# A change to a kernel

A Trainium2 kernel in raw Bass. Each change is traced through the code before it is run; then its result is given, and at the end why.

## The inputs

From the reference program:

~~~python
D_MODEL = 1024
BATCH = 1
SEQ = 256
DEPTH = 2
M_HEADS = 4
M_HEAD_DIM = 256
M_WIDTH = M_HEADS * M_HEAD_DIM
M_CHUNK = 128
CONV_WIDTH = 5
ATT_SLOTS = 8
ATT_HEAD_DIM = 64
ATT_PATTERNS = ((128, 1), (512, 4), (2048, 16))
N_PATTERNS = 3
ATT_HEADS = ATT_SLOTS * N_PATTERNS
ATT_WIDTH = ATT_HEADS * ATT_HEAD_DIM
ATT_OUT = ATT_SLOTS * ATT_HEAD_DIM
D_FF = -(-8 * D_MODEL // (3 * 256)) * 256
DN_ALPHA = (2 * DEPTH) ** 0.25
DN_BETA = (8 * DEPTH) ** -0.25
LN_EPS = 1e-5
NEG = -1e30
IN_SECTIONS = (2 * M_WIDTH, M_WIDTH, M_WIDTH, 4 * M_HEADS, 3 * ATT_WIDTH, 2 * D_MODEL)
N_IN = sum(IN_SECTIONS)
SSM_HEAD_DIM = 64
SSM_HEADS = D_MODEL // SSM_HEAD_DIM
SSM_WIDTH = SSM_HEADS * SSM_HEAD_DIM
SSM_GROUPS = 2
SSM_STATE = 128
SSM_CONV = 7
SSM_CHUNK = 128
ATTN_HEAD_DIM = 64
ATTN_HEADS = D_MODEL // ATTN_HEAD_DIM
ATTN_KV_HEADS = ATTN_HEADS // 4
ATTN_WIDTH = ATTN_HEADS * ATTN_HEAD_DIM
KV_WIDTH = ATTN_KV_HEADS * ATTN_HEAD_DIM
WINDOW = 128
ATTN_BLOCK = 128
def setup_inputs(seed=0):
    out = dict(first_inputs(seed))
    for name, value in second_inputs(seed + 1).items():
        if name != "x":
            out[name + "_2"] = value
    return out
def setup_inputs(seed=0):
    import zlib
    import numpy as np
    out = dict(_drawn_inputs(seed))
    spreads = {}
    factors = {'conv_w': 3.649,
     'conv_b': 64.0,
     'gn_w': 32.603,
     'b_ada': 3.549,
     'conv_b_2': 3.745,
     'attn_sink_2': 8.0,
     'ffn_conv_b_2': 8.0}
    for name, (base, spread) in spreads.items():
        noise = np.random.default_rng([zlib.crc32(name.encode()), seed]).standard_normal(out[name].shape)
        drawn = base * np.exp(spread * noise) if base else spread * noise
        out[name] = __import__('jax').numpy.asarray(drawn.astype(out[name].dtype))
    for name, factor in factors.items():
        out[name] = (out[name] * factor).astype(out[name].dtype)
    return out
~~~

## The kernel

This version passes the check below. Parts that the changes do not touch are left out, as marked.

~~~python
from contextlib import ExitStack
import math
import numpy as np
import concourse.bass as bass
from concourse import mybir
F32 = mybir.dt.float32
F32R = mybir.dt.float32r
ACT = mybir.ActivationFunctionType
ALU = mybir.AluOpType
AX = mybir.AxisListType.X
P = 128
T = 256
TT = T // P
D = 1024
KT = D // P
# ... lines 16 to 37 left out
BANKS = 4
# ... lines 39 to 41 left out
V_CB = V_CW + TAPS1 * 2 * KT
V_GN = V_CB + 2 * KT
V_LN1G, V_LN1B, V_LN2G, V_LN2B = (V_GN + KT * n for n in range(1, 5))
V_QS = V_LN2B + KT
# ... lines 46 to 50 left out
def due(chunks, step):
    def until(n):
        return n + (AHEAD - 1 if chunks[n][0] in PROMPT else AHEAD) if n >= 0 else AHEAD - 1
    n = chunks.index(step)
# ... lines 55 to 67 left out
def plan_first():
# ... lines 69 to 76 left out
    plan = [("u", 0)]
    for i in range(8):
        plan += [("qk", i)] + [("gate", 0)] * (i == 0) + [("gate_rows", 0)] * (i == 5) + [plain[i], ("qk_silu", i)]
        plan += [("h", i)] * (i < 4) + [("gate_send", 0)] * (i == 3)
# ... lines 81 to 84 left out
    plan += interleave(heads, ada[:KT])
# ... lines 86 to 95 left out
    plan += interleave(att, ada[KT:3 * KT // 2])
    plan += [("wa", 0), ("wa", 1), ("wb", 0), ("wb", 1), ("wa", 2), ("wa", 3)]
    plan += [("wo", i) for i in range(4)] + [("ln", 0), ("u", 1)]
    for i in range(FP + 1):
        if i < FP:
            plan += [("w1", i), ("w3", i)] + [("h", 4)] * (i == 0)
        if i >= 1:
            plan += [("w2", i - 1)]
        if i < 4:
            plan += [ada[3 * KT // 2 + i]]
        if 2 <= i < 2 + KT:
            plan += [("ada_next", i - 2)]
    return plan + [("ln", 1)]
PROMPT = ("o", "gbr", "xbc", "ak2", "av2", "aq2", "z", "wo2")
# ... lines 110 to 124 left out
def first_block(nc, ctx, A, hT, k):
    def sb(name, shape, dtype=F32):
        return ctx.enter_context(nc.sbuf_tensor(name, shape, dtype))
    def sem(name):
        return ctx.enter_context(nc.semaphore(name))
    ones_d, ident, eps, one = k["ones_d"], k["ident"], k["eps"], k["one"]
    vsum = k["vsum"]
    PB, MB = k["PB"], k["MB"]
# ... lines 133 to 151 left out
    scale = column("head_scale", [P, TT, 2], 128)
# ... lines 153 to 164 left out
    ctx.enter_context(nc.sbuf_tensor("area1", [P, (106 * KB + 512 + area - nc.sbuf_base) // 4], F32))
    def place(name, shape, at, dtype=F32):
        shift = 0 if at < 60 else 128 if name.startswith("uP") else 512 if at >= 76 else 0
        return nc.alloc_sbuf_tensor_at(name, shape, dtype, offset=area + at * KB + shift)
# ... lines 169 to 194 left out
    S = place("S", [P, 2, 2, 2 * T], 76)
# ... lines 196 to 204 left out
    sth = [cth, cacc]
    s_landed = [sem(f"weights_landed{i}") for i in range(RING)]
    s_used = sem("weights_used")
# ... lines 208 to 281 left out
    NB = [MB, PB]
    def local(step):
        kind, N = step
# ... lines 285 to 291 left out
        return (kind, N) in HELD1 or kind == "wa" and N % 4 == 3
# ... lines 293 to 295 left out
    def done(step):
        return 2 * MAIN1.index(step) + 2
    def turn(step):
        return ROTATED1.index(step) % BANKS
    def taken(step):
        kind, N, l, i = local(step)
# ... lines 302 to 306 left out
    def rests(step, half):
        return 2 * MAIN1.index(step) + half + 1
    def raw_half(step, half):
        return raw[:, CHUNKS1.index(step) % RING, half * HALF:(half + 1) * HALF]
    def part(w, step, half):
        return w[:, MAIN1.index(step) % SPLIT, half * HALF:(half + 1) * HALF]
    def subtract(eng, step, half):
        eng.wait_ge(s_hi, 2 * MAIN1.index(step) + half + 1)
# ... lines 315 to 322 left out
    def await_raw(sp, c):
        last = CHUNKS1[c]
        if last[0] in MODULATION:
            sp.wait_ge(s_ada, ADAS.index(last) + 1)
# ... lines 327 to 346 left out
    k.update(place=place, cen=cen, sq=sq, rstd=rstd, lnv=lnv, fold=fold, vecs=vecs, zc=zc, await_raw=await_raw,
             load_raw=load_raw, load_gates=load_gates, round_first=round_first, rest_first=rest_first,
             modulations=(s_ada, len(ADAS)), products=(s_used, 2 * len(MAIN1)), last_var=(s_var, 2 * DEPTH),
             wgates=(wgate, wgate_hi, wgate_lo), s_scaled=s_scaled, rstd1=rstd, turned=(s_hm, MH * DEPTH))
# ... lines 351 to 365 left out
    def tensor(pe):
# ... lines 367 to 369 left out
        def bank(step):
            n = ROTATED1.index(step)
            if n >= BANKS:
                pe.wait_ge(*taken(ROTATED1[n - BANKS]))
            return PB[n % BANKS]
# ... lines 375 to 389 left out
        def project_first(step, x, ready, idle=0):
# ... lines 391 to 393 left out
            slot = MAIN1.index(step) % SPLIT
# ... lines 395 to 403 left out
        def project_tokens(step, x):
            out = bank(step)
            split(step, 1)
            slot = MAIN1.index(step) % SPLIT
# ... lines 408 to 608 left out
    def scalar(act):
# ... lines 610 to 617 left out
        def round_weights(n, halves=(0, 1)):
# ... lines 619 to 621 left out
            c = CHUNKS1.index(step)
            act.wait_ge(s_landed[c % RING], 16 * (c // RING + 1))
            for half in halves:
# ... lines 625 to 627 left out
        for step in PLAN1:
# ... lines 629 to 649 left out
            elif kind == "gate_rows":
# ... lines 651 to 654 left out
                link(act.activation(lsg[:], lsg[:], ACT.Exp, scale=-1.0))
                act.activation(lsg[:], lsg[:], ACT.Ln, bias=one[0:MH, :]).then_inc(s_lsg, 1)
            elif kind == "qk":
# ... lines 658 to 660 left out
                for half in range(2):
                    tile = 2 * i + half
                    act.activation(sth[i % 2][:, half, :], PB[b][:, half * T:(half + 1) * T], ACT.Identity,
                                   scale=conv_w(l, pad, tile), bias=vecs[:, l, V_CB + tile:V_CB + tile + 1])
                act.activation(zc[:, i % 2, :, pad:pad + T], PB[b][:].rearrange("p (a t) -> p a t", a=2),
                               ACT.Copy).then_inc(s_zc, 1)
            elif kind == "qk_silu":
                act.wait_ge(s_cacc, N + 1)
                act.activation(qkT[:, 2 * i:2 * i + 2, :], sth[i % 2][:], ACT.Silu).then_inc(s_qk, 1)
# ... lines 670 to 673 left out
            elif kind == "v":
                b = result(step)
                for tt in range(TT):
                    ins = act.activation(vM[:, tt, i * T:(i + 1) * T], PB[b][:, tt * T:(tt + 1) * T], ACT.Copy,
                                         accum_out=vsum[:, tt, i, 1:2])
                ins.then_inc(s_v, 1)
            elif kind in ("aq", "ak", "av"):
                b = result(step)
                n = {"aq": 0, "ak": 6, "av": 12}[kind] + i
                if kind == "av":
                    act.activation(vA[:, :, i * T:(i + 1) * T], PB[b][:].rearrange("p (a t) -> p a t", a=2),
                                   ACT.Copy).then_inc(s_qkv, 1)
                else:
                    for half in range(2):
                        dst = qkA[:, 2 * n + half, :].rearrange("p (j a b) -> p j a b", j=2, b=2)
                        src = regrouped(PB[b][:, half * T:(half + 1) * T])
                        scale = vecs[:, l, V_QS + 2 * n + half:V_QS + 2 * n + half + 1] if kind == "aq" else 1.0
                        ins = act.activation(dst, src, ACT.Identity, scale=scale)
# ... lines 692 to 700 left out
            elif kind == "ml_centre":
# ... lines 702 to 706 left out
                link(act.activation(lnq[:], spread[:], ACT.Ln, scale=1.0 / MD, bias=eps[:, 0:1]))
                link(act.activation(inv[:], lnq[:], ACT.Exp, scale=-0.5))
                for tt in range(TT):
                    ins = act.activation(htok[:, N % 2, tt, :], htok[:, N % 2, tt, :], ACT.Copy,
                                         scale=inv[:, tt:tt + 1])
                ins.then_inc(s_mw, 1)
            elif kind == "ml_turn":
                act.wait_ge(s_mt, N + 1)
                act.activation(hm[:, 2 * i:2 * i + 2, :], PB[turn(step)][:].rearrange("p (a t) -> p a t", a=2),
                               ACT.Copy).then_inc(s_hm, 1)
            elif kind in ("o_take", "gbr_take"):
# ... lines 718 to 723 left out
                act.activation(sth[n % 2][:], PB[b][:].rearrange("p (a t) -> p a t", a=2), ACT.Tanh,
                               scale=0.5).then_inc(s_tho, 1)
            elif kind == "hm_out":
                act.wait_ge(s_hp, N + 1)
                for kt in (2 * i, 2 * i + 1):
                    ins = act.activation(hm_hi[:, kt, :], hm[:, kt, :], ACT.Copy, scale=vecs[:, l, V_GN + kt:V_GN + kt + 1])
# ... lines 730 to 742 left out
            elif kind == "att_e":
                b = i % 2
                act.wait_ge(s_am, N + 1)
                link(act.activation(nmx[:, b, :], mx[:, b, :], ACT.Copy, scale=-1.0))
# ... lines 747 to 750 left out
            elif kind == "ln":
# ... lines 752 to 763 left out
                act.activation(rstd[:], lnv[:], ACT.Exp, scale=-0.5).then_inc(s_rstd, 1)
# ... lines 765 to 776 left out
            elif kind == "w1":
# ... lines 778 to 780 left out
                act.activation(sth[i % 2][:], PB[b][:].rearrange("p (a t) -> p a t", a=2), ACT.Silu)\
                   .then_inc(s_th, 1)
    def vector(dve):
# ... lines 784 to 791 left out
        def modulate(step):
            kind, N, l, i = local(step)
            n, c = ADAS.index(step) + 1, CHUNKS1.index(step)
            dve.wait_ge(s_landed[c % RING], 16 * (c // RING + 1))
            at, to = (V_ADA, mod) if kind == "ada" else (V_NEXT, mod1)
            for half in range(2):
                w = raw_half(step, half)
                dve.tensor_tensor_reduce(out=w, in0=w, in1=k["cact"][:], scale=1.0, scalar=0.0, op0=ALU.mult,
# ... lines 800 to 804 left out
        def rest_weights(n, halves=(0, 1)):
            if n < len(MAIN1):
                first = CHUNKS1.index(MAIN1[n - 1]) + 1 if n else 0
                for c in range(first, CHUNKS1.index(MAIN1[n])) if 1 in halves else ():
                    modulate(CHUNKS1[c])
                for half in halves:
                    subtract(dve, MAIN1[n], half)
        def halves(ap):
            return ap.rearrange("p (a t) -> p a t", a=2)
# ... lines 814 to 820 left out
        for step in PLAN1:
# ... lines 822 to 879 left out
            elif kind == "qk":
                dve.wait_ge(s_zc, N + 1)
                conv = sth[i % 2]
# ... lines 883 to 914 left out
            elif kind == "ml_centre":
# ... lines 916 to 919 left out
                sums = PB[turn(("ml_values", N))][:, 0:TT * 4].rearrange("p (a d c) -> p a d c", a=TT, d=2)
                link(dve.scalar_tensor_tensor(out=scale[:], in0=sums[:, :, :, 0], scalar=-1.0, in1=ecol[:, :, :, i],
                                              op0=ALU.mult, op1=ALU.max))
                link(dve.tensor_tensor(scale[:], scale[:], sums[:, :, :, 0], ALU.max))
                link(dve.reciprocal(scale[:], scale[:]))
                dve.scalar_tensor_tensor(out=means[:], in0=sums[:, :, :, 1], scalar=1.0 / MD, in1=scale[:],
# ... lines 926 to 928 left out
                for tt in range(TT):
                    dve.wait_ge(s_mv, 2 * N + tt + 1)
                    ins = dve.tensor_scalar(htok[:, N % 2, tt, :], MB[2 + tt][:, MD:2 * MD], scale[:, tt, 1:2],
# ... lines 932 to 936 left out
                for tt in range(TT):
                    ins = dve.scalar_tensor_tensor(out=htok[:, N % 2, tt, :], in0=MB[2 + tt][:, 0:MD],
                                                   scalar=scale[:, tt, 0:1], in1=htok[:, N % 2, tt, :],
# ... lines 940 to 943 left out
            elif kind in ("o_take", "gbr_take"):
                n = i if kind == "o_take" else 4 + i
                dve.wait_ge(s_tho, 12 * l + n + 1)
                th = sth[n % 2]
# ... lines 948 to 962 left out
            elif kind == "att_s":
# ... lines 964 to 968 left out
                for odd in range(2):
                    for g in range(NPAT):
                        at, width = (0, T) if g == 0 else (T + (g - 1) * P, P)
                        table = j * T if g == 0 else 2 * T + (g - 1) * P
                        ins = dve.tensor_tensor_reduce(
                            out=S[:, b, odd, at:at + width], in0=MB[odd][:, at:at + width],
                            in1=dist[:, table:table + width], scale=slope(g, 2 * pair + odd), scalar=NEG,
# ... lines 976 to 991 left out
            elif kind == "wa" and i < 2:
                b = result(step)
                dve.tensor_tensor(mix[:, 2 * i:2 * i + 2, :], halves(PB[b][:]), gab[:, 2 * i:2 * i + 2, :],
                                  ALU.mult).then_inc(s_mix, 1)
            elif kind == "wb" and i == 0:
                dve.wait_ge(s_used, done(step))
                dve.wait_ge(s_mix, 6 * l + 2)
                for n in range(2):
                    f = 2 * n
                    link(dve.tensor_tensor(sth[n][:], halves(MB[n][:]), gab[:, KT + f:KT + f + 2, :], ALU.mult))
                    ins = dve.tensor_tensor(mix[:, f:f + 2, :], mix[:, f:f + 2, :], sth[n][:], ALU.add)
# ... lines 1003 to 1007 left out
            elif kind == "wb":
                dve.wait_ge(s_used, done(step))
                for n in range(2):
                    f = 4 + 2 * n
                    ins = dve.tensor_tensor(mix[:, f:f + 2, :], halves(MB[2 + n][:]), gab[:, KT + f:KT + f + 2, :], ALU.mult)
                ins.then_inc(s_mix, 1)
                dve.wait_ge(s_mix, 6 * l + 4)
            elif kind == "wa":
                b = result(step)
                pair = slice(2 * i, 2 * i + 2)
                link(dve.tensor_tensor(sth[i % 2][:], halves(PB[b][:]), gab[:, pair, :], ALU.mult))
                dve.tensor_tensor(mix[:, pair, :], mix[:, pair, :], sth[i % 2][:], ALU.add).then_inc(s_mix, 1)
# ... lines 1020 to 1026 left out
            elif kind == "wo":
                b = result(step)
                for half in range(2):
                    kt = 2 * i + half
                    dve.scalar_tensor_tensor(out=hT[:, kt, :], in0=PB[b][:, half * T:(half + 1) * T],
# ... lines 1032 to 1067 left out
            elif kind == "w3":
                b = result(step)
                dve.wait_ge(s_th, N + 1)
                if N:
                    dve.wait_ge(s_hidh, N)
                dve.tensor_tensor(hf[:], sth[i % 2][:], halves(PB[b][:]), ALU.mult).then_inc(s_hf, 1)
                dve.wait_ge(s_hf, N + 1)
                dve.wait_ge(s_hidh, N + 1)
                dve.tensor_tensor(hid_lo[:, 2 * i:2 * i + 2, :], hf[:], hid_hi[:, 2 * i:2 * i + 2, :].bitcast(F32),
                                  ALU.subtract).then_inc(s_hid, 1)
                dve.wait_ge(s_hid, N + 1)
    def gpsimd(pool):
        pool.wait_ge(k["s_rowd"], 16)
        for l in range(DEPTH):
            pool.wait_ge(s_u, 16 * l + 8)
            for to, x in ((uP_hi, u_hi), (uP_lo, u_lo)):
                for kt in range(KT):
                    ins = pool.tensor_copy(to[:, kt, :].rearrange("p (j a b) -> p j a b", j=2, b=2),
                                           regrouped(x[:, kt, :]))
            ins.then_inc(s_uP, 1)
    return {"sync": sync, "tensor": tensor, "scalar": scalar, "vector": vector, "gpsimd": gpsimd}
SH, SP, SG, SN = 16, 64, 2, 128
TAPS2, TAPS_FF = 7, 3
XBC = 12
AH, KV = 16, 4
WINDOW = 128
BUCKETS, MAX_DIST = 32, 128
RMS_EPS = 1e-6
V2_N1 = 0
V2_CW = V2_N1 + KT
V2_CB = V2_CW + TAPS2 * XBC
V2_D = V2_CB + XBC
V2_SN = V2_D + KT
V2_N2 = V2_SN + KT
V2_FW = V2_N2 + KT
V2_FB = V2_FW + TAPS_FF * FT
V2_SINK = V2_FB + FT
# ... lines 1105 to 1111 stand in the diff
COUNT2 = {"rms": 2, "dt": 1, "dt_rows": 1, "xbc": XBC // 2, "dt_columns": 1, "cb": 1, "ak2": 1, "av2": 1, "aq2": 4, "z": 4,
          "x_turn": 4, "ssd_decay": SH, "ssd_weights": SH, "ssd_values": SH // 2, "ssd_gate": SH // 2, "group_norm": 2, "att2_s": PAIRS, "att2_e": PAIRS, "att2_p": PAIRS, "att2_t": PAIRS, "att2_v": PAIRS, "wo2": 8, "wo2_rest": 8, "wo2_tail": 8, "wo2_rest_tail": 8,
# ... lines 1114 to 1120 stand in the diff
    plan += [("group_norm", "Gg".index(word)) if word in "Gg" else (kinds[word[0]], int(word[1:])) for word in SSD + ATT2]
    plan += [("rms", 1)]
    for i in range(FP + 1):
        if i < FP:
            plan += [("wg", i), ("wu", i)]
# ... lines 1126 to 1131 stand in the diff
MAIN2 = [s for s in CHUNKS2 if s[0] != "xbc" and s not in [("wg", FP * l) for l in range(DEPTH)]]
HELD2 = [("wd", FP * l + FP - 1) for l in range(DEPTH - 1)]
ROTATED2 = [s for s in PLAN2 if s[0] in WEIGHTED2 and s[0] not in ("wo2", "wd") or s[0] in ("group_norm", "rms") and s[1] % 2 == 0]
ROTATED2.append(("rms", 2 * DEPTH))
RAW0 = len(CHUNKS1) % RING
ENDS = {"hi": 2 * len(MAIN1), "lo_dve": 2 * len(MAIN1), "used": 2 * len(MAIN1), "u": 16 * DEPTH, "uf": 16 * DEPTH,
        "uh": 16 * DEPTH, "hid": DEPTH * FP, "hidh": DEPTH * FP, "hf": DEPTH * FP, "th": DEPTH * FP, "zc": 8 * DEPTH,
        "cacc": 8 * DEPTH, "asc": 2 * SLOTS * DEPTH, "am": SLOTS * DEPTH, "ae": SLOTS * DEPTH, "an": SLOTS * DEPTH, "at": 2 * SLOTS * DEPTH, "pt": 2 * SLOTS * DEPTH, "av": 2 * SLOTS * DEPTH,
        "o": SLOTS * DEPTH, "oh": SLOTS * DEPTH, "var": 2 * DEPTH, "rstd": 2 * DEPTH, "small": 32, "one": DEPTH,
        "gw_hi": DEPTH, "gw_lo": DEPTH, "pre": 16 * DEPTH}
XBC_ORDER = [i for kind, i in plan_second() if kind == "xbc"]
def slot2(c):
    return (c + RAW0) % RING
def landed2(c):
    return 16 * ((len(CHUNKS1) + c) // RING + 1)
def second_block(nc, ctx, A, hT, k):
    def sb(name, shape, dtype=F32):
        at = free[0]
        free[0] = at + -(-4 * math.prod(shape[1:]) // 32) * 32
        return nc.alloc_sbuf_tensor_at(name, shape, dtype, offset=at)
    def parked(name, shape):
        at = spare[0]
        spare[0] = at + -(-4 * math.prod(shape[1:]) // 32) * 32
        return nc.alloc_sbuf_tensor_at(name, shape, F32, offset=at)
    def sem(name):
        return ctx.enter_context(nc.semaphore(name))
    ones_d, ones_g, ident, eps, one = k["ones_d"], k["ones_m"], k["ident"], k["eps2"], k["one"]
    free, spare = [k["base"]], [k["cact_at"]]
    PB, MB = k["PB"], k["MB"]
    raw, w_hi, w_lo, u_hi, u_lo, weights_at = (k[n] for n in ("raw", "w_hi", "w_lo", "u_hi", "u_lo", "weights_at"))
    vec = parked("vec2", [P, DEPTH, V2_END])
    wdt = parked("wdt", [P, DEPTH, KT, 2 * SH])
    alog = parked("alog", [SH, DEPTH, 2])
    bdt = parked("bdt", [2 * SH, DEPTH])
    final = parked("final_weight", [P, KT])
    rstd = sb("rstd2", [P, T])
    lnv = sb("lnv2", [P, T])
    pad, padf = TAPS2 // 2, TAPS_FF // 2
    zc = sb("zc2", [P, 2, 2, T + 2 * pad])
    zf = sb("zf", [P, 2, 2, T + 2 * padf])
    cacc = sb("cacc2", [P, 2, T])
    cth = sb("cth2", [P, 2, T])
    aexp = sb("aexp", [SH, 2])
    cols = nc.alloc_sbuf_tensor_at("cols", [P, 2, TT, 2, SH], F32, offset=k["ones1_at"])
    band = sb("band", [P, AH, 3 * P])
    mx = sb("mx2", [P, ABUF, 2, 2])
    nmx = sb("nmx2", [P, ABUF, 2, 2])
    es = sb("es", [P, ABUF, 2, 2])
    den = sb("den2", [P, ABUF, 2, 2])
    sel_r = sb("sel_r", [3 * SH, SH], F32R)
    area = behind(weights_at, free[0], 64)
    def place(name, shape, at, dtype=F32):
        return nc.alloc_sbuf_tensor_at(name, shape, dtype, offset=area + at * KB)
    xbc = place("xbc", [P, XBC, T], 0)
    xtok = [place("xtok_fwd", [P, TT, D], 12), place("xtok_bwd", [P, TT, D], 26)]
    cbm = place("cbm", [P, SG, 3 * T], 20)
    tri = place("tri", [P, 3 * T], 74)
    W = place("W2", [P, WBUF, 3 * T], 37)
    dtr = place("dtr", [SH, 2, T], 43)
    spl = place("spl", [SH, 2, T], 45)
    dflat = place("dt_flat", [2 * SH, T], 45)
    acum = place("acum", [SH, 2, T], 47)
    one16 = place("one16", [SH, T], 49)
    decay = place("decay", [3 * SH, 2, T], 34, F32R)
    ac_hi, ac_lo = decay[0:SH], decay[2 * SH:3 * SH]
    yT = place("yT", [P, KT, T], 50)
    zs = place("zs", [P, KT, T], 58)
    qT = place("qT2", [P, KT, T], 66)
    kT = place("kT2", [P, KV, T], 74)
    vA = place("vA2", [P, TT, KV * 64], 78)
    sq = place("sq2", [P, KT, T], 0)
    grs = place("grs", [P, SG, T], 8)
    y_hi = place("y_hi", [P, KT, T], 58, F32R)
    y_lo = place("y_lo", [P, KT, T], 50, F32R)
    o_hi = place("o2_hi", [P, KT, T], 26, F32R)
    o_lo = place("o2_lo", [P, KT, T], 34, F32R)
    S = place("S2", [P, ABUF, 2, 2, T], 12)
    PT = place("PT2", [P, 2, 4, P], 42)
    sqn = place("sqn", [P, KT, T], 0)
    uf = place("uf", [P, KT, T], 58)
    uw = place("u_unscaled", [P, KT, T], 66)
    hid_hi = place("hid2_hi", [P, FT, T], 0, F32R)
    hid_lo = place("hid2_lo", [P, FT, T], 22, F32R)
    hf = place("hf2", [P, 2, T], 44)
    sems = k["sems"]
    (s_hi, s_lo_dve, s_used, s_u, s_uf, s_uh, s_hid, s_hidh, s_hf, s_th, s_zc, s_cacc, s_asc, s_am, s_ae, s_an,
     s_at, s_pt, s_av, s_o, s_oh, s_var, s_rstd, s_small, s_landed, s_dve, s_act, s_one16, s_dw_hi, s_dw_lo, s_x) = (
        sems[n] for n in ("s_hi", "s_lo_dve", "s_used", "s_u", "s_uf", "s_uh", "s_hid", "s_hidh", "s_hf", "s_th",
        "s_zc", "s_cacc", "s_asc", "s_am", "s_ae", "s_an", "s_at", "s_pt", "s_av", "s_o", "s_oh", "s_var",
        "s_rstd", "s_small", "s_landed", "s_dve", "s_act", "s_one", "s_gw_hi", "s_gw_lo", "s_pre"))
    s_const = sem("constants2_ready")
    s_yf = sem("ssd_norm_float_ready")
    s_yh = sem("ssd_norm_rounded")
    s_bandd = sem("bias_band_landed")
    s_tri = sem("triangle_landed")
    s_sq = sem("rms_squares_ready")
    s_sq0 = sem("first_rms_squares_ready")
    s_uw = sem("unscaled_u_ready")
    s_ahead = sem("first_chunk_scaled")
    s_sum0 = sem("first_rms_input_ready")
    s_bank = sem("output2_bank_done")
    s_dt = sem("dt_projected")
    s_dtb = sem("dt_biased")
    s_dtd = sem("dt_rows_landed")
    s_sp = sem("softplus_part_ready")
    s_ac = sem("decay_rows_ready")
    s_ach = sem("decay_rows_rounded")
    s_acl = sem("decay_rows_rest")
    s_colt = sem("decay_columns_turned")
    s_col = sem("decay_columns_ready")
    s_xbc = sem("conv2_ready")
    s_cb = sem("cb_done")
    s_cbm = sem("cb_masked")
    s_xt = sem("x_turned")
    s_xtok = sem("x_tokens_ready")
    s_bc = sem("decay_spread")
    s_ex = sem("decay_exponents_ready")
    s_ee = sem("decay_exps_ready")
    s_w = sem("ssd_weights_ready")
    s_y = sem("ssd_values_done")
    s_yT = sem("ssd_output_ready")
    s_zth = sem("z_tanh_ready")
    s_zs = sem("z_silu_ready")
    s_yg = sem("ssd_gated")
    s_ysq = sem("ssd_squares_ready")
    s_yvar = sem("ssd_mean_done")
    s_yrs = sem("ssd_rstd_ready")
    s_yn = sem("ssd_normalised")
    s_k = sem("keys_ready")
    s_v = sem("values_ready")
    s_q = sem("queries_ready")
    s_zf = sem("ff_conv_input_ready")
    s_fc = sem("ff_conv_sum_ready")
    sth = [cth, cacc]
    PIECES = [(0, 0, 0, T), (0, 1, P, T), (1, 0, 0, P), (1, 1, 0, T)]
    PLACE = [0, T, T + P, 2 * T]
    def local(step):
        kind, N = step
        return kind, N, *divmod(N, COUNT2[kind])
    def held(l, i):
        return [CHUNKS2.index(("wu", FP * l))] if i == 1 else ()
    def rounded_at(step):
        later = [("wu", FP * l) for l in range(DEPTH)]
# ... lines 1275 to 1281 stand in the diff
        return 2 * CHUNKS2.index(step) + 2
    def rests(step, half):
        return 2 * MAIN2.index(step) + half + 1
    def raw_half(step, half):
        return raw[:, slot2(CHUNKS2.index(step)), half * HALF:(half + 1) * HALF]
    def part(w, step, half):
        return w[:, MAIN2.index(step) % SPLIT, half * HALF:(half + 1) * HALF]
    def subtract(eng, step, half):
        eng.wait_ge(s_hi, ENDS["hi"] + 2 * MAIN2.index(step) + half + 1)
        eng.tensor_tensor(part(w_lo, step, half), raw_half(step, half), part(w_hi, step, half).bitcast(F32),
                          ALU.subtract).then_inc(s_lo_dve, 1)
    def turn(step):
        return ROTATED2.index(step) % BANKS
    def taken(step):
        kind, N, l, i = local(step)
        if kind == "xbc":
            return s_zc, ENDS["zc"] + 6 * l + XBC_ORDER.index(i) + 1
        return {"rms": (s_rstd, ENDS["rstd"] + N + 1), "group_norm": (s_yrs, N + 1), "ak2": (s_k, l + 1), "av2": (s_v, l + 1), "aq2": (s_q, N + 1), "z": (s_zs, N + 1),
                "wg": (s_zf, N + 1), "wu": (s_hf, ENDS["hf"] + N + 1)}[kind]
    def sync(sp):
        sp.wait_ge(*k["modulations"])
        sp.dma_start(vec[:], A["vec2"]).then_inc(s_small, 16)
        sp.dma_start(wdt[:], A["wdt"]).then_inc(s_small, 16)
        sp.dma_start(alog[:], A["alog"]).then_inc(s_small, 16)
        sp.dma_start(bdt[:], A["bdt"]).then_inc(s_small, 16)
        sp.dma_start(final[:], A["final"]).then_inc(s_small, 16)
        for c in range(len(CHUNKS2)):
            if c < RING:
                k["await_raw"](sp, len(CHUNKS1) - RING + c)
            if c == RING:
                sp.wait_ge(*k["last_var"])
                sp.dma_start(tri[:], A["tri"]).then_inc(s_tri, 16)
            if c >= RING:
                last = CHUNKS2[c - RING]
                if last not in MAIN2:
                    sp.wait_ge(s_used, ENDS["used"] + done(last))
                else:
                    sp.wait_ge(s_lo_dve, ENDS["lo_dve"] + rests(last, 1))
            sp.dma_start(raw[:, slot2(c), :], A["stream2"][c]).then_inc(s_landed[slot2(c)], 16)
            if CHUNKS2[c][0] == "wg" and CHUNKS2[c][1] in [FP * l + 2 for l in range(DEPTH - 1)]:
                sp.wait_ge(s_o, ENDS["o"] + SH // 2 * (CHUNKS2[c][1] // FP + 1))
# ... lines 1323 to 1327 left out
    def tensor(pe):
# ... lines 1329 to 1331 left out
        def bank(step):
            n = ROTATED2.index(step)
            if n >= BANKS:
                pe.wait_ge(*taken(ROTATED2[n - BANKS]))
            return PB[n % BANKS]
# ... lines 1337 to 1349 left out
        def project_unsplit(step, x):
            out, c = bank(step), CHUNKS2.index(step)
# ... lines 1352 to 1358 left out
        def project_unsplit_first(step, x, ready):
            out, c = bank(step), CHUNKS2.index(step)
# ... lines 1361 to 1370 left out
        def project_ahead(step, norm, sums):
            out, c = bank(step), CHUNKS2.index(step)
# ... lines 1373 to 1392 left out
        def project_first(step, x, ready):
            out = bank(step)
            split(step, 1)
            slot = MAIN2.index(step) % SPLIT
# ... lines 1397 to 1406 left out
        def accumulate(step, banks, x, tile, first, last, halves=(0, 1), tiles=range(KT)):
            for kt in halves:
# ... lines 1409 to 1439 left out
        def attention_scores(l, n):
# ... lines 1441 to 1448 left out
            for a in range(2):
                for odd in range(2):
                    lo = 64 * odd
                    m = pe.matmul(MB[odd][:, a * T:(a + 1) * T], qT[lo:lo + 64, 2 * kv + a, j * P:(j + 1) * P],
# ... lines 1453 to 1480 left out
        for step in PLAN2:
            kind, N, l, i = local(step)
            if kind == "rms":
                sums = bank(step) if N == 0 else PB[turn(step)] if i == 0 else MB[0]
                project_ahead(("xbc", 6 * l + XBC_ORDER[0]) if i == 0 else ("wg", FP * l), N, sums)
# ... lines 1486 to 1491 left out
            elif kind == "dt_columns":
# ... lines 1493 to 1499 left out
            elif kind == "xbc":
# ... lines 1501 to 1506 left out
            elif kind == "av2":
                out = bank(step)
                split(step, 1)
                slot = MAIN2.index(step) % SPLIT
# ... lines 1511 to 1517 left out
            elif kind == "cb":
                pe.wait_ge(s_xbc, 6 * l + 2)
                for g in range(SG):
                    for s in range(TT):
                        m = pe.matmul(MB[g][:, s * T:(s + 1) * T], xbc[:, KT + g, s * P:(s + 1) * P],
                                      xbc[:, KT + SG + g, :], start=True, stop=True)
                m.then_inc(s_cb, 1)
            elif kind == "x_turn":
                pe.wait_ge(s_xbc, 6 * l + 6)
# ... lines 1527 to 1531 left out
                for b in range(4):
                    m = pe.transpose(MB[2 + i % 2][:, b * P:(b + 1) * P], xbc[:, t0 + b, tt * P:(tt + 1) * P], ident[:])
# ... lines 1534 to 1571 left out
            elif kind in ("wo2", "wo2_rest", "wo2_tail", "wo2_rest_tail"):
# ... lines 1573 to 1578 left out
                if i == 7:
                    accumulate_last(step, PB, (o_hi, o_lo), 2 * (i % 4), 2 * l + 1)
                else:
                    accumulate(("wo2", N), PB, (y_hi, y_lo) if i < 4 else (o_hi, o_lo), 2 * (i % 4), i == 0, False,
# ... lines 1583 to 1597 left out
    def scalar(act):
# ... lines 1599 to 1606 left out
        def round_weights(n, halves=(0, 1)):
            if n >= len(CHUNKS2) or CHUNKS2[n] not in MAIN2:
                return
            act.wait_ge(s_landed[slot2(n)], landed2(n))
            main = MAIN2.index(CHUNKS2[n])
            for half in halves:
# ... lines 1613 to 1616 left out
                act.activation(part(w_hi, CHUNKS2[n], half), raw_half(CHUNKS2[n], half), ACT.Copy).then_inc(s_hi, 1)
        def halves(ap):
            return ap.rearrange("p (a t) -> p a t", a=2)
        def centre_tap(out, x, l, weight, bias):
            for half in range(2):
                ins = act.activation(out[:, half, :], x[:, half, :], ACT.Identity, scale=column(l, weight + half),
                                     bias=column(l, bias + half))
            return ins
        for step in PLAN2:
            kind, N, l, i = local(step)
            if step in CHUNKS2:
                for n in rounded_at(step):
                    round_weights(n)
            if kind == "rms":
# ... lines 1631 to 1641 left out
                out = PB[turn(step)] if i == 0 else MB[0]
                link(act.activation(lnv[:], out[:, 0:T], ACT.Ln, bias=eps[:, 0:1]))
                act.activation(rstd[:], lnv[:], ACT.Exp, scale=-0.5).then_inc(s_rstd, 1)
# ... lines 1645 to 1656 left out
            elif kind == "dt_rows":
                act.wait_ge(s_dtd, 32 * l + 32)
                act.preload_act_table_set(LOG_EXP)
                link(act.activation(aexp[:], alog[:, l], ACT.Exp))
                link(act.activation(spl[:], dtr[:], ACT.Abs))
                link(act.activation(spl[:], spl[:], ACT.Exp, scale=-1.0))
                act.activation(spl[:], spl[:], ACT.Ln, bias=one[0:SH, :]).then_inc(s_sp, 1)
            elif kind == "xbc":
                b, n = result(step), 6 * l + XBC_ORDER.index(i)
                if n >= 2:
                    act.wait_ge(s_xbc, n - 1)
                if i == XBC_ORDER[0]:
                    act.wait_ge(s_ahead, 2 * l + 1)
                    centre_tap(sth[n % 2], zc[:, n % 2, :, pad:pad + T], l, V2_CW + pad * XBC + 2 * i, V2_CB + 2 * i)\
                        .then_inc(s_zc, 1)
                else:
                    centre_tap(sth[n % 2], halves(PB[b][:]), l, V2_CW + pad * XBC + 2 * i, V2_CB + 2 * i)
                    act.activation(zc[:, n % 2, :, pad:pad + T], halves(PB[b][:]), ACT.Copy).then_inc(s_zc, 1)
                for c in rounded_behind(l, i):
                    round_weights(c)
                act.wait_ge(s_cacc, ENDS["cacc"] + n + 1)
                act.activation(xbc[:, 2 * i:2 * i + 2, :], sth[n % 2][:], ACT.Silu).then_inc(s_xbc, 1)
            elif kind == "ak2":
                b = result(step)
                act.wait_ge(s_cbm, l + 1)
                for half in range(2):
                    for lo in (0, 64):
                        ins = act.activation(kT[lo:lo + 64, half::2, :], halves(PB[b][64 * half:64 * half + 64, :]),
                                             ACT.Copy)
                ins.then_inc(s_k, 1)
            elif kind == "av2":
                b = result(step)
                act.activation(vA[:], halves(PB[b][:]), ACT.Copy).then_inc(s_v, 1)
            elif kind == "aq2":
                b = result(step)
                dst = qT[:, 2 * i:2 * i + 2, :].rearrange("p a (j t) -> p (a j) t", t=P)[:, :, ::-1]
                act.activation(dst, PB[b][:].rearrange("p (a t) -> p a t", t=P), ACT.Copy, scale=0.125)\
# ... lines 1694 to 1704 stand in the diff
                act.activation(ac_hi, acum[:], ACT.Copy).then_inc(s_ach, 1)
            elif kind == "ssd_decay":
                act.wait_ge(s_ex, SH * l + i + 1)
                act.activation(W[:, i % WBUF, :], W[:, i % WBUF, :], ACT.Exp).then_inc(s_ee, 1)
            elif kind == "ssd_gate":
                act.wait_ge(s_yg, KT * l + i + 1)
                act.activation(sq[:, i, :], yT[:, i, :], ACT.Square).then_inc(s_ysq, 1)
            elif kind == "group_norm":
                act.wait_ge(s_yvar, N + 1)
                if i == 0:
                    act.preload_act_table_set(LOG_EXP)
                out = PB[turn(step)] if i == 0 else MB[2]
                link(act.activation(grs[:, i, :], out[:, 0:T], ACT.Ln, bias=eps[:, 0:1]))
                act.activation(grs[:, i, :], grs[:, i, :], ACT.Exp, scale=-0.5).then_inc(s_yrs, 1)
                for n in range(2):
                    pair = slice(4 * i + 2 * n, 4 * i + 2 * n + 2)
                    act.wait_ge(s_yf, 2 * N + n + 1)
                    act.activation(y_hi[:, pair, :], yT[:, pair, :], ACT.Copy).then_inc(s_yh, 1)
            elif kind == "att2_t":
                for odd in (1, 0):
                    act.wait_ge(s_at, ENDS["at"] + 2 * N + 2 - odd)
                    if N:
                        act.wait_ge(s_av, ENDS["av"] + 2 * N)
                    act.activation(PT[:, odd].rearrange("p a b -> p (a b)"), MB[2 + odd][:], ACT.Copy).then_inc(s_pt, 1)
            elif kind == "att2_v":
                kv, j = divmod(i, 2)
                act.wait_ge(s_av, ENDS["av"] + 2 * N + 2)
                act.activation(o_hi[:, 2 * kv:2 * kv + 2, j * P:(j + 1) * P][:, :, ::-1],
                               halves(MB[2][:, 0:2 * P]), ACT.Copy).then_inc(s_oh, 1)
            elif kind == "att2_e":
                b = i % ABUF
                act.wait_ge(s_am, ENDS["am"] + N + 1)
                act.activation(es[:, b], es[:, b], ACT.Exp)
                for odd in range(2):
                    for a in range(2):
                        ins = act.activation(S[:, b, odd, a, :], S[:, b, odd, a, :], ACT.Exp,
                                             bias=nmx[:, b, odd, a:a + 1], accum_out=den[:, b, odd, a:a + 1])
                ins.then_inc(s_ae, 1)
            elif kind == "wg":
# ... lines 1744 to 1746 left out
                if i == 0:
                    act.wait_ge(s_ahead, 2 * l + 2)
                    centre_tap(sth[0], zf[:, 0, :, padf:padf + T], l, V2_FW + padf * FT, V2_FB).then_inc(s_zf, 1)
                else:
                    centre_tap(sth[i % 2], halves(PB[b][:]), l, V2_FW + padf * FT + 2 * i, V2_FB + 2 * i)
                    act.activation(zf[:, i % 2, :, padf:padf + T], halves(PB[b][:]), ACT.Copy).then_inc(s_zf, 1)
            elif kind == "wu":
                act.wait_ge(s_fc, N + 1)
                act.activation(sth[i % 2][:], sth[i % 2][:], ACT.Silu).then_inc(s_th, 1)
                act.wait_ge(s_hf, ENDS["hf"] + N + 1)
                act.activation(hid_hi[:, 2 * i:2 * i + 2, :], hf[:], ACT.Copy).then_inc(s_hidh, 1)
    def vector(dve):
# ... lines 1759 to 1780 left out
        def rest_weights(n, halves=(0, 1)):
            if n < len(CHUNKS2) and CHUNKS2[n] in MAIN2:
                for half in halves:
                    subtract(dve, CHUNKS2[n], half)
        def spread(ap):
            return ap.rearrange("p (o t) -> p o t", o=1).to_broadcast([P, 2, T])
        def scale_ahead(step, to):
            dve.wait_ge(s_used, ENDS["used"] + done(step))
            dve.tensor_tensor(to, two(PB[turn(step)][:]), spread(rstd[:]), ALU.mult).then_inc(s_ahead, 1)
# ... lines 1790 to 1815 left out
        for step in PLAN2:
            kind, N, l, i = local(step)
            if step in CHUNKS2:
# ... lines 1819 to 1849 left out
                link(dve.tensor_tensor(dflat[:], MB[1][0:2 * SH, 0:T], rstd[0:2 * SH, :], ALU.mult))
                dve.tensor_scalar(dflat[:], dflat[:], bdt[:, l:l + 1], None, ALU.add).then_inc(s_dtb, 1)
            elif kind == "dt_rows":
                dve.wait_ge(s_dtd, 32 * l + 32)
                dve.wait_ge(s_sp, l + 1)
                link(dve.scalar_tensor_tensor(out=dtr[:], in0=dtr[:], scalar=0.0, in1=spl[:], op0=ALU.max, op1=ALU.add))
                for d in range(2):
                    ins = dve.tensor_scalar(spl[:, d, :], dtr[:, d, :], aexp[:, d:d + 1], -1.0, ALU.mult, ALU.mult)
                link(ins)
                dve.wait_ge(s_one16, ENDS["one"] + 2 * l + 2)
                for d, way in ((0, slice(None)), (1, slice(None, None, -1))):
                    ins = dve.tensor_tensor_scan(acum[:, d, way], one16[:], spl[:, d, way], 0.0, ALU.mult, ALU.add)
                ins.then_inc(s_ac, 1)
            elif kind == "dt_columns":
                dve.wait_ge(s_colt, l + 1)
                dve.tensor_copy(cols[:].rearrange("p a b c d -> p (a b c d)"), MB[3][:, 0:8 * SH]).then_inc(s_col, 1)
                dve.wait_ge(s_ach, l + 2)
                dve.tensor_tensor(ac_lo, acum[:], ac_hi.bitcast(F32), ALU.subtract).then_inc(s_acl, 1)
            elif kind == "xbc":
                n = 6 * l + XBC_ORDER.index(i)
                if i == XBC_ORDER[0]:
                    scale_ahead(step, zc[:, n % 2, :, pad:pad + T])
                dve.wait_ge(s_zc, ENDS["zc"] + n + 1)
                convolve(l, sth[n % 2], zc[:, n % 2], V2_CW, 2 * i, TAPS2, XBC).then_inc(s_cacc, 1)
                for c in rounded_behind(l, i):
                    rest_weights(c)
                dve.wait_ge(s_cacc, ENDS["cacc"] + n + 1)
            elif kind == "cb":
                dve.wait_ge(s_cb, l + 1)
                dve.wait_ge(s_tri, 16 * l + 16)
                for g in range(SG):
                    for (d, s, t0, t1), at in zip(PIECES, PLACE):
                        ins = dve.tensor_tensor(cbm[:, g, at:at + t1 - t0], MB[g][:, s * T + t0:s * T + t1],
                                                tri[:, at:at + t1 - t0], ALU.mult)
                ins.then_inc(s_cbm, 1)
                dve.wait_ge(s_cbm, l + 1)
# ... lines 1886 to 1892 stand in the diff
                    dve.wait_ge(s_col, l + 1)
                dve.wait_ge(s_xt, N + 1)
                for d in range(2):
                    to = xtok[d][:, i // 2, i % 2 * 512:i % 2 * 512 + 512].rearrange("p (h c) -> p h c", c=SP)
                    dt = cols[:, 1, i // 2, d, i % 2 * 8:i % 2 * 8 + 8].rearrange("p (h o) -> p h o", o=1)
                    ins = dve.tensor_tensor(to, MB[2 + i % 2][:].rearrange("p (h c) -> p h c", c=SP),
                                            dt.to_broadcast([P, 8, SP]), ALU.mult)
                ins.then_inc(s_xtok, 1)
            elif kind == "ssd_decay":
                dve.wait_ge(s_bc, SH * l + i + 1)
                if i >= WBUF:
                    dve.wait_ge(s_y, SH * l + 2 * ((i - WBUF) // 2) + 2)
                for (d, s, t0, t1), at in zip(PIECES, PLACE):
                    ins = dve.tensor_scalar(W[:, i % WBUF, at:at + t1 - t0], MB[i % 2][:, d * T + t0:d * T + t1],
                                            cols[:, 0, s, d, i:i + 1], 0.0, ALU.subtract, ALU.min)
                ins.then_inc(s_ex, 1)
            elif kind == "ssd_weights":
                dve.wait_ge(s_ee, SH * l + i + 1)
                w = W[:, i % WBUF, :]
                dve.tensor_tensor(w, w, cbm[:, i // (SH // SG), :], ALU.mult).then_inc(s_w, 1)
            elif kind == "ssd_gate":
                dve.wait_ge(s_y, SH * l + 2 * i + 2)
                dve.scalar_tensor_tensor(out=yT[:, i, :], in0=xbc[:, i, :], scalar=column(l, V2_D + i),
                                         in1=MB[2 + i % 2][:, 0:T], op0=ALU.mult, op1=ALU.add).then_inc(s_yT, 1)
                dve.wait_ge(s_yT, KT * l + i + 1)
                dve.wait_ge(s_zs, 4 * l + i // 2 + 1)
                dve.scalar_tensor_tensor(out=yT[:, i, :], in0=zs[:, i, :], scalar=0.5, in1=yT[:, i, :],
                                         op0=ALU.mult, op1=ALU.mult).then_inc(s_yg, 1)
            elif kind == "group_norm":
                dve.wait_ge(s_yg, 4 * N + 4)
                dve.wait_ge(s_yrs, N + 1)
                for n in range(2):
                    for kt in range(4 * i + 2 * n, 4 * i + 2 * n + 2):
                        ins = dve.scalar_tensor_tensor(out=yT[:, kt, :], in0=yT[:, kt, :], scalar=column(l, V2_SN + kt),
                                                       in1=grs[:, i, :], op0=ALU.mult, op1=ALU.mult)
                    ins.then_inc(s_yf, 1)
                for n in range(2):
                    pair = slice(4 * i + 2 * n, 4 * i + 2 * n + 2)
                    dve.wait_ge(s_yh, 2 * N + n + 1)
                    dve.tensor_tensor(y_lo[:, pair, :], yT[:, pair, :], y_hi[:, pair, :].bitcast(F32),
                                      ALU.subtract).then_inc(s_yn, 1)
            elif kind == "att2_s":
# ... lines 1935 to 1942 left out
                for odd in range(2):
                    for a in range(2):
                        ins = dve.tensor_tensor_reduce(out=S[:, b, odd, a, :], in0=MB[odd][:, a * T:(a + 1) * T],
                                                       in1=band[:, 4 * kv + odd + 2 * a, at:at + T], scale=1.0,
# ... lines 1947 to 1966 left out
            elif kind == "wo2" and i == 7:
                for n in range(4):
# ... lines 1969 to 1972 left out
                    add(2 * l + 1, n, PB[n])
                dve.wait_ge(s_x, ENDS["pre"] + 8 * l + 4)
            elif kind == "wg":
# ... lines 1976 to 1978 left out
                convolve(l, sth[i % 2], zf[:, i % 2], V2_FW, 2 * i, TAPS_FF, FT).then_inc(s_fc, 1)
            elif kind == "wu":
# ... lines 1981 to 1985 left out
                dve.tensor_tensor(hf[:], sth[i % 2][:], two(PB[b][:]), ALU.mult).then_inc(s_hf, 1)
# ... lines 1987 to 2000 left out
    k.update(last_bank=PB[ROTATED2.index(("rms", 2 * DEPTH)) % BANKS], sqn=sqn, y=uf, rstd2=rstd, lnv2=lnv, final=final, s_sq=s_sq)
    return {"sync": sync, "tensor": tensor, "scalar": scalar, "vector": vector, "gpsimd": gpsimd}
def epilogue(nc, ctx, A, hT, k):
    def sem(name):
        return ctx.enter_context(nc.semaphore(name))
# ... lines 2006 to 2021 left out
    def scalar(act):
# ... lines 2023 to 2030 left out
        act.activation(rstd[:], lnv[:], ACT.Exp, scale=-0.5).then_inc(s_rstd, 1)
# ... lines 2032 to 2039 left out
def prologue(nc, ctx, A, hT, k):
    def sem(name):
        return ctx.enter_context(nc.semaphore(name))
    place, cen, sq, rstd, lnv, fold, vecs, zc = (
        k[n] for n in ("place", "cen", "sq", "rstd", "lnv", "fold", "vecs", "zc"))
# ... lines 2045 to 2058 left out
    psum = k["PB"]
    wgate, wgate_hi, wgate_lo = k["wgates"]
    k.update(s_rowc=s_rowc, s_rowd=s_rowd, bias_row=bias_row)
# ... lines 2062 to 2088 left out
    def scalar(act):
# ... lines 2090 to 2100 left out
        act.activation(rstd[:], lnv[:], ACT.Exp, scale=-0.5).then_inc(s_rstd, 1)
# ... lines 2102 to 2106 left out
    def vector(dve):
# ... lines 2108 to 2125 left out
        for i in range(KT):
# ... lines 2127 to 2131 left out
            for half in range(2):
                part = w[:, i, half * HALF:(half + 1) * HALF]
                dve.tensor_tensor_reduce(out=part, in0=part, in1=k["cact"][:], scale=1.0, scalar=0.0, op0=ALU.mult,
# ... lines 2135 to 2149 left out
def build(nc, A):
    with ExitStack() as ctx:
        def sb(name, shape, dtype=F32):
            return ctx.enter_context(nc.sbuf_tensor(name, shape, dtype))
# ... lines 2154 to 2157 left out
        k["PB"] = [ctx.enter_context(nc.psum_tensor(f"projected{i}", [P, 2 * T], F32)) for i in range(BANKS)]
        k["MB"] = [ctx.enter_context(nc.psum_tensor(f"mixed{i}", [P, 2 * T], F32)) for i in range(4)]
# ... lines 2160 to 2238 left out
def layout(inputs):
# ... lines 2240 to 2254 left out
    chunks2 = {"z": columns(w2[:, :, 0:1024]), "xbc": columns(w2[:, :, 1024:2560]), "aq2": columns(w2[:, :, 2592:3616]),
# ... lines 2256 to 2262 left out
    out = {
        "stream2": in_order(chunks2, CHUNKS2, COUNT2),
# ... lines 2265 to 2293 left out
~~~

## The check

Each version is built for the chip and then run in the instruction-level simulator with its race detector on. The run must end, and the outputs must be finite and agree with the reference within bounds. A version can fail by a data race, a semaphore race, a deadlock, NaN or inf, wrong values, a read of memory that it has not written, or a refusal by the build. The simulator fills memory that was never written with NaN and refuses most reads of bytes that still belong to an earlier tile. The race detector takes semaphore waits and drains, with what follows from them, as order. Queue order serves between TensorE's matmuls and transposes, except in the row-tile case below; on another engine it does not order a compute instruction's write after an earlier compute instruction's read, whatever the distance. It also counts as data races, when nothing orders them, two engines on one PSUM bank and 32-partition quadrant, reads included; two matmuls from different row tiles of one tiling mode into one bank and quadrant; and two Pool instructions in which different Q7 cores both read or both write the same 16 partitions, the cores being counted from each operand's start partition. A wait on an engine's compute instruction covers its earlier compute instructions. Most reads of SBUF or PSUM bytes last written under another tensor's name are refused, padding included.

## Change 1, to the kernel above

~~~diff
--- before.py
+++ after.py
@@ -1105,7 +1105,7 @@
 V2_END = V2_SINK + AH
 PAIRS = AH // 2
 AHEAD_OF_VALUES = 5
-SSD = """z0 z1 x0 x1 z2 x2 x3 D0 D1 W0 W1 z3 V0 D2 D3 W2 W3 k0 Y0 V1 D4 D5 W4 W5 l0 Y1 V2 D6 D7 W6 W7 q0 Y2 V3 D8 D9 W8 W9 q1 Y3
+SSD = """z1 z2 x0 x1 x2 x3 D0 D1 W0 W1 z3 V0 D2 D3 W2 W3 k0 Y0 V1 D4 D5 W4 W5 l0 Y1 V2 D6 D7 W6 W7 q0 Y2 V3 D8 D9 W8 W9 q1 Y3
 V4 D10 D11 W10 W11 G q2 Y4 V5 D12 D13 W12 W13 q3 Y5 V6 D14 D15 W14 W15 a0 Y6 b0""".split()
 ATT2 = """V7 s0 a1 c1 Y7 e0 s1 b1 d1 p0 g e1 s2 p1 t0 a2 v0 e2 c2 s3 p2 t1 b2 e3 v1 d2 s4 p3 t2 a3 e4 v2 c3 s5 p4 t3 b3 e5 v3 d3 s6 p5
 t4 a4 e6 v4 c4 s7 p6 t5 b4 d4 a5 e7 v5 c5 p7 t6 b5 d5 a6 v6 c6 t7 b6 v7 d6 a7""".split()
@@ -1114,7 +1114,7 @@
           "wg": FP, "wu": FP, "wd": FP, "add": 1}
 def plan_second():
     plan = [("rms", 0), ("xbc", 4), ("dt", 0), ("xbc", 5), ("dt_rows", 0), ("xbc", 0), ("cb", 0)]
-    plan += [("xbc", 1), ("dt_columns", 0), ("xbc", 2), ("xbc", 3)]
+    plan += [("xbc", 1), ("dt_columns", 0), ("z", 0), ("xbc", 2), ("xbc", 3)]
     kinds = {"z": "z", "x": "x_turn", "D": "ssd_decay", "W": "ssd_weights", "V": "ssd_values", "Y": "ssd_gate", "k": "ak2",
              "l": "av2", "q": "aq2", "s": "att2_s", "e": "att2_e", "p": "att2_p", "t": "att2_t", "v": "att2_v",
              "a": "wo2", "b": "wo2_rest", "c": "wo2_tail", "d": "wo2_rest_tail"}
@@ -1126,6 +1126,7 @@
         if i >= 1:
             plan += [("wd", i - 1)]
     return plan + [("add", 0)]
+Z_BEHIND = {0: 0, 2: 1, 3: 2}
 WEIGHTED2 = ("xbc", "ak2", "av2", "aq2", "z", "wo2", "wg", "wu", "wd")
 PLAN2 = [(kind, COUNT2[kind] * l + i) for l in range(DEPTH) for kind, i in plan_second()]
 CHUNKS2 = [s for s in PLAN2 if s[0] in WEIGHTED2]
@@ -1275,7 +1276,7 @@
         return [n for n in due(CHUNKS2, step) if n < len(CHUNKS2) and step not in HELD2
                 and CHUNKS2[n] not in later and (CHUNKS2[n][0] != "z" or CHUNKS2[n][1] % 4 == 3)]
     def rounded_behind(l, i):
-        return [CHUNKS2.index(("z", 4 * l + i - 1))] if 1 <= i <= 3 else []
+        return [CHUNKS2.index(("z", 4 * l + Z_BEHIND[i]))] if i in Z_BEHIND else []
     def column(l, at):
         return vec[:, l, at:at + 1]
     def done(step):
@@ -1694,11 +1695,7 @@
                    .then_inc(s_q, 1)
             elif kind == "z":
                 b = result(step)
-                if i < 2:
-                    act.wait_ge(s_xbc, 6 * l + 6)
-                if N >= 2:
-                    act.wait_ge(s_zs, N - 1)
-                act.activation(sth[i % 2][:], halves(PB[b][:]), ACT.Tanh, scale=0.5).then_inc(s_zth, 1)
+                act.activation(zs[:, 2 * i:2 * i + 2, :], halves(PB[b][:]), ACT.Tanh, scale=0.5).then_inc(s_zth, 1)
             elif kind == "dt_columns":
                 act.wait_ge(s_one16, ENDS["one"] + 2 * l + 2)
                 act.wait_ge(s_ac, l + 1)
@@ -1886,7 +1883,7 @@
             elif kind == "z":
                 dve.wait_ge(s_zth, N + 1)
                 b = turn(step)
-                dve.scalar_tensor_tensor(out=zs[:, 2 * i:2 * i + 2, :], in0=sth[i % 2][:], scalar=1.0,
+                dve.scalar_tensor_tensor(out=zs[:, 2 * i:2 * i + 2, :], in0=zs[:, 2 * i:2 * i + 2, :], scalar=1.0,
                                          in1=two(PB[b][:]), op0=ALU.add, op1=ALU.mult).then_inc(s_zs, 1)
             elif kind == "x_turn":
                 if i == 0:
~~~

### Trace

1. The diff, hunk by hunk.
 - `SSD`: the leading words `z0 z1 x0 x1 z2 x2 x3` become `z1 z2 x0 x1 x2 x3`. This touches the order of PB banks and raw slots.
 - `plan_second`: `("z", 0)` goes between `dt_columns` and `("xbc", 2)`.
 - `Z_BEHIND = {0: 0, 2: 1, 3: 2}` is a new table.
 - `rounded_behind`: xbc steps 0, 2, 3 now round z0, z1, z2, instead of steps 1, 2, 3. This touches `w_hi`, `w_lo`, `s_hi`, `s_lo_dve`.
 - ACT `z`: tanh is written to `zs` instead of `sth`; the waits on `s_xbc` and `s_zs` go.
 - DVE `z`: `in0` becomes `zs`, in place.

2. Orders per layer. `XBC_ORDER` stays 4,5,0,1,2,3. CHUNKS2 was x4 x5 x0 x1 x2 x3 z0 z1 z2 z3; it becomes x4 x5 x0 x1 z0 x2 x3 z1 z2 z3, positions 0 to 9, and position 10 on is unchanged. Each z occurs once: z0 in the head, z1, z2 and z3 in `SSD`. MAIN2 excludes xbc, so its order z0 z1 z2 z3 is unchanged, as are its slots.

3. Does the rounding order still match MAIN2, since `s_hi` and `s_lo_dve` are counted by index? `rounded_at` filters every z except `% 4 == 3`, so z0, z1, z2 are rounded only behind xbc 0, 2, 3: ascending, each before its projection (positions 4, 7, 8). z3 comes from `due`. With z in `PROMPT`, chunk 9 falls due at about position 10 − AHEAD: z2 for AHEAD 2, z1 for AHEAD 3, both after xbc 3. Only AHEAD of 4 or more would put z3 at xbc 3 or earlier, ahead of z2.

4. The value of AHEAD is in lines left out, as is the tail of `due`. Rounding that far ahead would normally go with as many split slots. A split slot holds 2048 floats in each of `w_hi` and `w_lo`, 16 KiB together; four are 64 KiB. With the 106 KiB area, 16 KiB of `u_hi`/`u_lo` and 8 KiB of `hT` that is 194 KiB before any raw ring slot of 8 KiB each, against about 208 KiB usable by the Trainium skill's SBUF page. Two raw slots would already exceed it. This makes 4 unlikely without proving it; the printed code shows no inversion.

5. Can rounding wait for a chunk that cannot land? xbc 0 (position 2) needs z0 (4); xbc 2 (5) needs z1 (7); xbc 3 (6) needs z2 (8). The distance is 2 where it was 3. With RING 3, chunk 7 needs chunk 4's rest: `s_lo_dve` for z0, subtracted on DVE in xbc 0. Chunk 8 needs chunk 5, xbc 2, used by PE already. With RING 4, chunk 4 needs chunk 0 used, and in layer 0 `c == RING` adds the wait on `last_var` and the `tri` load. Each dependency points backwards.

6. Queue cycle around the moved z0. PE order: x1, dt_columns, z0, x2. ACT: xbc 0 rounds z0 before waiting on `s_cacc`; DVE increments `s_cacc` before `rest_weights`, which waits for `s_hi`. No cycle. ACT dt_columns waits on `s_ac`, incremented by DVE in dt_rows, earlier. DVE dt_columns waits on `s_colt` and `s_ach`, whose printed producer is ACT's dt_columns rounding; neither has z0 as its source in the printed lines. DVE z0 then waits on `s_zth`, and ACT's z0 needs only PE's z0. It closes.

7. PSUM banks, layer 0: rms 0, x4 1, x5 2, x0 3, x1 0, z0 1, x2 2, x3 3, z1 0, z2 1, z3 2. z0 waits for x4's `s_zc`; x2 waits for x5's; z1 waits for x1's. z2 waits on `(s_zs, N + 1)` = 1, from DVE's z0, which stands before xbc 2 in DVE's queue. ACT's tanh and DVE's product both read bank 1, but `dve.wait_ge(s_zth, N + 1)` separates them. The next writer waits on `s_zs`, which follows both reads. For layer 1 the lookup by `ROTATED2.index` gives the same chain with N = 4.

8. The new write to `zs` at KiB 58 to 66: who still holds those bytes? `uf` and `y_hi` are both at 58. In layer 1, `y_hi` of layer 0 was read by `wo2`, and the rms that follows has already reused the place as `uf`. `uf` feeds `u_hi` and `u_lo`. z0's projection reads both; earlier xbc projections take them behind a `ready` argument. The exact `s_u` lines are left out; ACT's tanh follows `result(step)`. Uses in the early window, such as `dtr` 43, `spl` 45, `acum` 47, `one16` 49 to 50 and `tri` 74, do not reach 58. `yT` ends at 58 and `qT` begins at 66. In layer 0, `uf` has replaced the first block there too.

9. Does the later overlay meet an unfinished `zs`? ssd_gate waits `s_zs` at `4 * l + i // 2 + 1`, reads `zs[:, i, :]`, then increments `s_yg`. group_norm waits for `s_yg` 4 and 8, then increments `s_yf`, and ACT waits on `s_yf` before writing `y_hi`. Group 0 covers tiles 0 to 3, the gates 0 to 3. The order holds without the removed ACT wait on `s_zs`.

10. The removed waits guarded `sth`. z now neither reads nor writes it. xbc n = 4 writes `sth[0]` after `s_xbc >= 3`, which covers the Silu of n = 2; n = 5 waits for 4, covering n = 3. The next other writer is `wg`: ACT i = 0 waits on `s_ahead`, which lies behind the second rms and so behind PE's x_turn wait on `s_xbc` at `6 * l + 6`. Both Silu reads are covered. x_turn itself holds that wait, so no reader of `xbc` depended on the deleted one.

11. Operand legality. ACT reads PSUM and writes float32 SBUF, 2 by 256 per partition. DVE has one PSUM input and one SBUF input, and its output coincides exactly with `in0`, not at a shift. The PSUM page's limit of one tensor input from PSUM is met. The read is under the name `zs`, written by the tanh just before; tiles 2i and 2i+1 are disjoint for i = 0 to 3. No size changes.

12. Values: (tanh(z/2) + 1) · z, halved in ssd_gate, is the same SiLU. Tanh moves between Silu activations, while `preload_act_table_set(LOG_EXP)` stands in dt_rows and group_norm. The Trainium skill's ScalarE page says a load is put before every activation that needs one, so the cost is time only.

13. Weighing: no fault follows from the printed lines. The riskiest new access is the early ACT write of z0's tanh into `zs` over `uf`, closed by `result(step)` behind a projection that consumes `u_lo`. The remaining doubt is AHEAD in step 4. The forecast is a pass.

Verdict before the run: it passes the check (chance of passing: 86 in 100).

### Result

The version failed with a data race.

~~~text
RaceCondition: Single-core race (core 0)
WRITE(zs_131) without proper synchronization with prior op READ(uf_144) which is PE instruction #9076, but this WRITE is only synchronized with PE instructions through #9067.
Prior Instruction I-10758 :  PE Matmult out=[dt.float32@projected2_set+256:[[512, 128], [1, 256]]] in=[dt.float32@uf_144_set:[[2048, 128], [1, 256]], dt.float32@raw_set+5120:[[6144, 128], [1, 128]]] start_tensor_calc=True stop_tensor_calc=False tile_size=(128, 128) tile_position=(0, 0) 
Current Instruction I-18660 : ACT Activation wait:S[weights_used]>=350 out=[dt.float32@zs_131_set:[[2048, 128], [1, 512]]] in=[dt.float32@projected1_set:[[512, 128], [1, 512]], 0, 0.5, 0] func=ActivationFunctionType.Tanh  update:S[z_tanh_ready]++1
~~~

## Trying a fix

The message sets ACT's tanh, out `zs_131`, in `projected1`, against PE matmul #9076, which reads `uf_144` and `raw` and writes `projected2` from column 256. `zs` and `uf` are both placed at 58. Trace step 7 gives `projected1` to z0 and `projected2` to x2, next on PE. The tanh follows only `result(step)`, `weights_used` 350, hence PE #9067. Eight matmuls for x2's first half and then the first of its second, with start set, make #9076. Step 8 assumed that z0's projection ended the use of `uf`, but x2 and x3 still read it. The new `("z", 0)` before `("xbc", 2)` set this off. A repair can order the tanh behind x3, the last xbc chunk of the layer. Waiting there also covers DVE's in-place product, which waits for `s_zth`; going back to `sth` would leave DVE's `zs` write exposed.

~~~diff
--- before.py
+++ after.py
@@ -1696,4 +1696,6 @@
             elif kind == "z":
                 b = result(step)
+                if i == 0:
+                    act.wait_ge(s_used, ENDS["used"] + done(("xbc", 6 * l + 3)))
                 act.activation(zs[:, 2 * i:2 * i + 2, :], halves(PB[b][:]), ACT.Tanh, scale=0.5).then_inc(s_zth, 1)
             elif kind == "dt_columns":
~~~

The wait covers every xbc matmul in both layers; z1 to z3 are projected after x3 anyway. The new risk is a deadlock. PE's x2 and x3 need banks 2 and 3, released by x5 and x0, and raw chunks whose slots x0 and x1 have freed in the likely ring of three. All stand before z0 on ACT, so the wait should end. A reader of `uf` in a left-out line, or a hidden second fault, remains possible. A pass is likely. Chance of passing: 86 in 100.

The patched version passed the check.

The run confirms that holding z0's tanh behind x3 cures the race without a deadlock; it was not run on a chip. The projection stays moved and `sth` stays free, but the tanh's overlap with x2 and x3 is given up, and ACT's and DVE's xbc 2 work queues behind the wait. "All stand before z0 on ACT" is false of the raw slots: PE's x0 and x1 free them. The eight-matmul split and x3's read of `uf` rest on left-out lines.

## Why change 1 failed

By the check's rule, as by the Trainium skill's overview, only a semaphore orders two engines, and a wait on PE's z0 covers PE's earlier work, not its later work. In the passing kernel z0 stood after x3 on PE, and DVE wrote `zs`. A chip is exposed too: tiles 0 and 1 of `uf` may already hold tanh values when xbc 2, and likely xbc 3, multiply them (not run).

The trace in hindsight. Step 8 failed. It said "`uf` feeds `u_hi` and `u_lo`" and asked only whether z0's own inputs were ready, assuming those were the readers. Its clause that "earlier xbc projections take them" is false too: the message shows x2 reading `uf`. `MAIN2` excludes "xbc", `project_unsplit(step, x)` does not go by `MAIN2` but looks its chunk up in `CHUNKS2`, and `uw` is the unscaled copy, so scaled xbc projections point to `uf` itself, though the body of `project_unsplit` is left out. Step 2 had already listed x2 and x3 after z0.

Step 10 was true of `sth` but incomplete: beyond the readers of `xbc`, it did not ask what else the removed wait `act.wait_ge(s_xbc, 6 * l + 6)` ordered. It held the tanh, and so DVE's write to `zs`, behind the layer's xbc projections; the change removed both that wait and z0's place after x3. The patched version puts such an order back for z0 through `s_used`. Step 13 closed its riskiest access on "a projection that consumes `u_lo`", which says nothing about later readers. Step 5's open choice of RING is settled by the message: 6144 floats of `raw` make three slots of 2048.

To carry over. When a change moves a step earlier and writes its result sooner into an overlaid buffer, list every reader of the old tenant that now sits later in another engine's queue. A semaphore from the moved step's own work does not cover those reads.
